# A change to a kernel

A Trainium2 kernel in Tile. Each change is traced through the code before it is run; then its result is given, and at the end why.

## The inputs

From the reference program:

~~~python
D_MODEL = 1024
BATCH = 1
SEQ = 256
DEPTH = 2
N_META = 16
BLOCK = 128
N_PAD = BLOCK - N_META
FOX_HEADS = 8
FOX_HEAD_DIM = D_MODEL // 16
FOX_WIDTH = FOX_HEADS * FOX_HEAD_DIM
GLA_HEADS = 4
GLA_WIDTH = D_MODEL // 2
GLA_DV = GLA_WIDTH // GLA_HEADS
GLA_DK = GLA_DV // 2
GLA_KWIDTH = GLA_HEADS * GLA_DK
GLA_GATE_RANK = 16
GLA_GATE_TEMP = 16.0
D_FF = ((8 * D_MODEL // 3 + 127) // 128) * 128
RMS_EPS = 1e-6
SPLIT_SIZES = (FOX_WIDTH, FOX_WIDTH, FOX_WIDTH, FOX_HEADS, GLA_KWIDTH, GLA_KWIDTH, GLA_WIDTH, GLA_GATE_RANK, GLA_WIDTH, D_MODEL, D_MODEL)
N_IN = 3 * FOX_WIDTH + FOX_HEADS + 2 * GLA_KWIDTH + 2 * GLA_WIDTH + GLA_GATE_RANK + 2 * D_MODEL
N_A_LAYERS = DEPTH // 2
N_B_LAYERS = DEPTH - N_A_LAYERS
MEM_TOKENS = 256
D_FF_2 = 2816
HEAD_DIM = 64
MEM_HEADS = 4
MEM_WIDTH = MEM_HEADS * HEAD_DIM
MLSTM_HEADS = 4
MLSTM_HEAD_DIM = 192
MLSTM_WIDTH = MLSTM_HEADS * MLSTM_HEAD_DIM
MLSTM_CHUNK = 128
CONV_WIDTH = 4
HEADS_PER_GROUP = 4
NUM_BUCKETS = 32
def setup_inputs(seed=0):
    out = dict(first_inputs(seed))
    for name, value in second_inputs(seed + 1).items():
        if name != "x":
            out[name + "_2"] = value
    return out
def setup_inputs(seed=0):
    import zlib
    import numpy as np
    out = dict(_drawn_inputs(seed))
    spreads = {}
    factors = {'g_gla_out': 2.799,
     'g_pre_ffn2': 3.656,
     'g_post_ffn2': 5.236,
     'ffn1_norm_2': 8.0,
     'ffn2_norm_2': 8.0,
     'mix_norm_2': 7.617,
     'mem_norm_2': 8.0,
     'mem_q_norm_2': 8.0,
     'mem_k_norm_2': 8.0,
     'a_h_norm_2': 41.966,
     'b_q_norm_2': 42.457,
     'kv_norm_2': 33.094,
     'kv_k_norm_2': 37.492,
     'rel_bias_2': 50.829}
    for name, (base, spread) in spreads.items():
        noise = np.random.default_rng([zlib.crc32(name.encode()), seed]).standard_normal(out[name].shape)
        drawn = base * np.exp(spread * noise) if base else spread * noise
        out[name] = __import__('jax').numpy.asarray(drawn.astype(out[name].dtype))
    for name, factor in factors.items():
        out[name] = (out[name] * factor).astype(out[name].dtype)
    return out
~~~

## The kernel

This version passes the check below. Parts that the changes do not touch are left out, as marked.

~~~python
import math
from contextlib import ExitStack
import numpy as np
import concourse.bass as bass
import concourse.tile as tile
from concourse import mybir
F32 = mybir.dt.float32
I32 = mybir.dt.int32
F32R = mybir.dt.float32r
AF = mybir.ActivationFunctionType
ALU = mybir.AluOpType
AX = mybir.AxisListType
D = 1024
KT = D // 128
SEQ = 256
META = 16
TM = META + SEQ
DFF = 2816
KF = DFF // 128
EPS = 1e-6
NEG = -1e30
LEVELS = (64, 32, 16, 8, 4, 2, 1)
DIL = ((128, 1), (512, 4), (2048, 16))
NB = 32
MAXD = 2048
HK = 383
CST = {"ident": (0, 128), "cmask": (128, 272), "tmask": (400, 128), "b64": (528, 2), "s192": (530, 24), "col": (554, 4)}
NCST = 558
GAINS = [(n, 2 * KT) for n in ("g_pre_ffn1", "g_post_ffn1", "g_pre_mix", "g_post_mix", "g_pre_ffn2", "g_post_ffn2")]
GAINS += [("g_gla_out", 8), ("b_alpha", 4), ("a_h_norm_2", 6), ("kv_norm_2", KT)]
GAINS += [(n, 2 * KT) for n in ("ffn1_norm_2", "ffn2_norm_2", "mix_norm_2", "mem_norm_2")] + [("a_conv_2", 48)]
HALF = [("mem_q_norm_2", 2), ("mem_k_norm_2", 2), ("b_q_norm_2", 1), ("kv_k_norm_2", 1)]
GCOL, NGAIN = {}, 0
# ... lines 34 to 38 left out
def laid_out(inputs):
    f = lambda a: np.ascontiguousarray(a)
    out = {n: f(inputs[n]) for n in INS}
    out["xT"] = f(np.concatenate([inputs["meta_tokens"], inputs["x"][0]]).T)
    out["memT"] = f(np.asarray(inputs["mem_2"])[0].T)
    cols = [np.reshape(inputs[n], (-1, 128)).T for n, _ in GAINS]
    cols += [np.tile(np.reshape(inputs[n], (-1, 64)).T, (2, 1)) for n, _ in HALF]
    out["gains"] = f(np.concatenate(cols, axis=1))
    return out
def t5_bucket(dist):
    e = NB // 2
    d_f = np.maximum(dist, 1).astype(np.float32)
    large = e + (np.log(d_f / np.float32(e)) / np.float32(math.log(MAXD / e)) * np.float32(NB - e)).astype(np.int32)
    large = np.minimum(large, NB - 1)
    return np.where(dist < e, dist, large)
# ... lines 54 to 84 left out
class Norm:
    def __init__(self, kern, T, gain=None, tag="x", ahead=0):
        self.kern, self.T, self.gain, self.tag, self.ahead = kern, T, gain, tag, ahead
        self.x, self.sum, self.n, self.rb, self.later, self.last = [None] * KT, None, 0, None, [], []
    def pair(self, k):
        return self.kern.pair(self.tag, self.T)
    def add(self, k, h):
        self.scaled(k, h)
        self.add_square(h)
    def scaled(self, k, h):
        kern, nc = self.kern, self.kern.nc
        g = kern.gain(self.gain, k)
        hi, lo = self.x[k] = self.pair(k)
        nc.scalar.activation(out=hi, in_=h, func=AF.Copy, scale=g)
        nc.vector.scalar_tensor_tensor(out=lo, in0=h, scalar=g, in1=hi.bitcast(F32), op0=ALU.mult, op1=ALU.subtract)
    def add_square(self, h):
        kern, nc = self.kern, self.kern.nc
        q = kern.square(h, self.T)
        self.n += 1
        if self.n > KT - self.ahead:
            self.last.append(q)
        elif self.n == 1:
            self.sum = q
        else:
            nc.vector.tensor_add(out=self.sum, in0=self.sum, in1=q)
    def raw(self):
# ... lines 111 to 113 left out
        bl = kern.blocks(self.T)
        p = kern.ps("pd")
        for j, t in enumerate((self.sum, *self.last)):
            for i, b in enumerate(bl):
                o = 96 if j and b == 144 else 0
                kern.mm(p[o:128, i:i + 1], t[:, b + o:b + 128], kern.col[:, 0:1], j == 0 and i == 0, j == len(self.last))
        r = kern.rstd_of(p[:, 0:len(bl)], len(bl))
        p = kern.ps("pd")[:, 0:self.T]
        kern.rows_to_bc(r, self.T, p)
        return p
    def r(self):
        if self.rb is None:
            p = self.raw()
            self.rb = self.kern.t("rb", [128, TM], 2)[:, 0:self.T]
            self.kern.nc.scalar.copy(out=self.rb, in_=p)
        return self.rb
PSUM = {"ps": 2, "pa": 2, "pb": 2, "pd": 2}
PAIRS = {"x": 8, "hid": 22, "r": 2}
SINGLES = {"h": 20, "t": 6, "u": 6, "uq": 2}
ROOM = {"av": (2048, 3), "ag": (2048, 3), "al": (2048, 2), "ak": (2048, 2), "fs": (1664, 2), "ft": (1536, 2),
        "fm": (2048, 1), "big": (8192, 2)}
class Kern:
    def __init__(self, ctx, tc, a, out, upto=99):
        self.tc, self.nc, self.a, self.out, self.upto = tc, tc.nc, a, out, upto
        pool = lambda name, bufs=1, **kw: ctx.enter_context(tc.tile_pool(name=name, bufs=bufs, **kw))
        self.wp = pool("wp", 2)
        self.hp = pool("hp", 4)
        self.cp = pool("cp")
        self.sp = pool("sp")
        self.tp = pool("tp", 2)
        self.pp = pool("pp", space=bass.MemoryType.PSUM)
        self.dp = pool("dp", 1, space=bass.MemoryType.DRAM)
        self.n = 0
        self.fill, self.block = False, 1
    def nm(self, s):
        self.n += 1
        return f"{s}_{self.n}"
    def ps(self, tag):
        return self.pp.tile([128, 512], F32, tag=tag, bufs=PSUM[tag], name=self.nm(tag))
    def pair(self, tag, T, dtype=F32R):
        t = self.sp.tile([128, 2, TM], dtype, tag=tag, bufs=PAIRS[tag], name=self.nm(tag))
        return t[:, 0, 0:T], t[:, 1, 0:T]
    def wide(self, tag, *shape):
        t = self.sp.tile([128, 2 * TM], F32, tag=tag, bufs=PAIRS[tag], name=self.nm(tag))
        return self.cut(t, shape)
    def s(self, tag, T=TM, p=128):
        return self.sp.tile([128, TM], F32, tag=tag, bufs=SINGLES[tag], name=self.nm(tag))[0:p, 0:T]
    def room(self, tag, *shape):
        size, bufs = ROOM[tag]
        return self.cut(self.sp.tile([128, size // 4], F32, tag=tag, bufs=bufs, name=self.nm(tag)), shape)
    def cut(self, t, shape):
        t = t[0:shape[0], 0:math.prod(shape[1:])]
        if len(shape) > 2:
            ax = "abc"[:len(shape) - 1]
            t = t.rearrange(f"p ({' '.join(ax)}) -> p {' '.join(ax)}", **dict(zip(ax, shape[1:])))
        return t
    def t(self, tag, shape, bufs=2, dtype=F32):
        return self.tp.tile(list(shape), dtype, tag=tag, bufs=bufs, name=self.nm(tag))
    def c(self, tag, shape, dtype=F32):
        return self.cp.tile(list(shape), dtype, tag=tag, name=tag)
    def wtile(self):
        return self.wp.tile([128, 2048], F32, tag="w", name=self.nm("w"))
    def load(self, w, k0, kn, c0, cw, dst=None):
        if dst is None:
            dst = self.wtile()[:, 0:kn * cw].rearrange("p (k c) -> p k c", k=kn)
        self.nc.sync.dma_start(out=dst, in_=w[k0 * 128:(k0 + kn) * 128, c0:c0 + cw].rearrange("(k p) c -> p k c", p=128))
        return dst
    def split_w(self, w, big=False, eng=None):
        k = w.shape[1]
        if big:
            t = self.room("big", 128, 2, KT, 128)[:, :, 0:k].bitcast(F32R)
            hi, lo = t[:, 0], t[:, 1]
        else:
            hi, lo = (self.hp.tile([128, KT, 128], F32R, tag=t, name=self.nm(t))[:, 0:k, :] for t in ("wh", "wl"))
        self.nc.scalar.copy(out=hi, in_=w)
        (eng or self.nc.vector).tensor_sub(out=lo, in0=w, in1=hi.bitcast(F32))
        return hi, lo
    def split(self, x, tag, flip=False):
        hi, lo = self.pair(tag, x.shape[1])
        v = u = lambda t: t
        if flip:
            u = lambda t: t.rearrange("p (b t) -> p b t", b=2)
            v = lambda t: u(t)[:, :, ::-1]
        self.nc.scalar.copy(out=v(hi), in_=u(x))
        self.nc.vector.tensor_sub(out=v(lo), in0=u(x), in1=v(hi.bitcast(F32)))
        return hi, lo
    def mm(self, ps, lhsT, rhs, start, stop):
        self.nc.tensor.matmul(ps, lhsT, rhs, start=start, stop=stop, skip_group_check=True)
    def rows(self, x):
        hi, lo = (t[0:x.shape[0]] for t in self.pair("r", x.shape[1]))
        self.nc.scalar.copy(out=hi, in_=x)
        self.nc.vector.tensor_sub(out=lo, in0=x, in1=hi.bitcast(F32))
        return hi, lo
    def row(self, n, i, m=128):
        return self.one[0:n, i:i + 1].to_broadcast([n, m])
    def spread(self, ps, sel, rows, cut, start, stop):
        hi, lo = rows
        self.mm(ps, sel, hi[:, cut], start, False)
        self.mm(ps, sel, lo[:, cut], False, stop)
    def mm3(self, ps, w, k, x, start, stop):
        (wh, wl), (xh, xl) = w, x
        self.mm(ps, wh[:, k, :], xh, start, False)
        self.mm(ps, wh[:, k, :], xl, False, False)
        self.mm(ps, wl[:, k, :], xh, False, stop)
    def tr(self, ps, x):
        p = x.shape[0]
        self.nc.tensor.transpose(ps, x, self.ident[0:p, 0:p])
    def linear(self, w, c0, nm, x, T, evac, first=False, big=True, tags=(), order=None):
        K = len(x)
        step = 2048 // (K * 128)
        wt = [None]
        def get(m):
            if m % step == 0:
                wt[0] = self.load(w, 0, K, c0 + m * 128, min(step, nm - m) * 128)
            return wt[0][:, :, m % step * 128:(m % step + 1) * 128]
        self.tiles(range(nm), get, x, T, evac, first, big, tags, order)
    def tiles(self, todo, get, x, T, evac, first=False, big=True, tags=(), order=None):
        K, n = len(x), 0
        if first:
            n = min(4, len(todo))
            ws = [self.split_w(get(m), big and i > 1, self.nc.gpsimd if i > 1 and self.block == 1 else None) for i, m in enumerate(todo[:n])]
            order = order or range(K)
            pss = [self.ps((("ps", "pa") if first is True else first)[i // 2])[:, 0:T] for i in range(n)]
            for k in order:
                for i in range(n):
                    self.mm3(pss[i], ws[i], k, x[k], k == order[0], k == order[-1])
            for i in range(n):
                evac(todo[i], pss[i])
        for i, m in enumerate(todo[n:]):
            with self.tc.high_priority(offset=200 if self.fill else 0):
                w = self.split_w(get(m), eng=self.nc.gpsimd if first and i < 2 else None)
            p = self.ps((tags + ("ps",) * len(todo))[i])[:, 0:T]
            for k in range(K):
                self.mm3(p, w, k, x[k], k == 0, k == K - 1)
            with self.tc.high_priority(offset=200 if self.fill else 0):
                evac(m, p)
    def small(self, parts, x, T):
        ws = self.wtile()[:, 0:KT * 128].rearrange("p (k c) -> p k c", k=KT)
        self.nc.gpsimd.memset(ws, 0.0)
        for c, ap in parts:
            n = ap.shape[1]
            self.nc.sync.dma_start(out=ws[:, :, c:c + n], in_=ap.rearrange("(k p) c -> p k c", p=128))
        w = self.split_w(ws)
        p = self.ps("ps")[:, 0:T]
        for k in range(KT):
            self.mm3(p, w, k, x[k], k == 0, k == KT - 1)
        return p
    def blocks(self, T):
        return [0, 128] if T == 256 else [0, 128, 144]
    def rsqrt(self, v, n):
        nc = self.nc
        t = lambda: self.t("rq", [128, 32], 6)[:, 0:n]
        stt = lambda o, i0, c, i1, op0: nc.vector.scalar_tensor_tensor(out=o, in0=i0, scalar=c, in1=i1, op0=op0, op1=ALU.mult)
        i = self.t("ri", [128, 32], 2, I32)[:, 0:n]
        nc.vector.tensor_scalar(out=i, in0=v.bitcast(I32), scalar1=-0.5, scalar2=float(0x5F1FFFF9), op0=ALU.mult, op1=ALU.add)
# ... lines 269 to 280 left out
    def rstd_of(self, p, n):
        v = self.t("rv", [128, 32], 2)[:, 0:n]
        self.nc.vector.tensor_scalar_add(v, p, EPS)
        return self.rsqrt(v, n)
    def rows_to_bc(self, r, T, ps):
        for i, b in enumerate(self.blocks(T)):
            o = 96 if b == 144 else 0
            self.nc.tensor.transpose(ps[:, b + o:b + 128], r[o:128, i:i + 1].to_broadcast([128 - o, 128]), self.ident[o:128, o:128])
    def square(self, x, T):
        q = self.s("t", T)
        self.nc.scalar.activation(out=q, in_=x, func=AF.Square)
        return q
    def gain(self, name, k):
        o = GCOL[name] + k
        return self.gains[:, o:o + 1]
    def times(self, y, ps, r, scale=None):
        r = r()
        if scale is None:
            self.nc.vector.tensor_mul(out=y, in0=ps, in1=r)
        else:
            self.nc.vector.scalar_tensor_tensor(out=y, in0=ps, scalar=scale, in1=r, op0=ALU.mult, op1=ALU.mult)
        return y
    def gate_up(self):
        return self.wtile().rearrange("p (k j c) -> p k j c", k=KT, j=2)
    def ffn(self, n, wg, wu, wd, T, evac, big=True, then=None, start=None):
        nc = self.nc
        x, r = n.x, n.r
        hid = [None] * KF
        pair = {}
        def done(i, p):
            m = i // 2
            pair[i % 2] = p
            if i % 2:
                g = self.times(self.s("t", T), pair[0], r)
                nc.scalar.activation(out=g, in_=g, func=AF.Silu)
                u = self.times(self.s("t", T), p, r)
                nc.vector.tensor_mul(out=u, in0=u, in1=g)
                hid[m] = self.split(u, "hid")
        wt = [None]
        def get(i):
            if i % 2 == 0:
                c0 = i // 2 * 128
                if start and i == 0:
                    wt[0] = start
                else:
                    wt[0] = self.gate_up()
                    self.load(wg, 0, KT, c0, 128, wt[0][:, :, 0, :])
                    self.load(wu, 0, KT, c0, 128, wt[0][:, :, 1, :])
            return wt[0][:, :, i % 2, :]
        self.tiles(range(2 * KF), get, x, T, done, start is None, big, ("pb", "pb"))
        for q in range(4):
            pss = [self.ps("ps")[:, 0:T] for _ in range(2)]
# ... lines 333 to 338 left out
            for m in range(2):
                evac(q * 2 + m, pss[m])
            if then and q < 2:
                then(q)
    def post(self, h, T, gname, half, gain):
        nc = self.nc
        ys, ny = [None] * KT, Norm(self, T, ahead=1)
        def evac(m, p):
            ny.add_square(p)
            ys[m] = self.s("h", T)
            nc.scalar.activation(out=ys[m], in_=p, func=AF.Copy, scale=self.gain(gname, m))
        def finish():
            r = ny.raw()
            new, n = [], Norm(self, T, gain)
            for k in range(KT):
                y = ys[k]
                if half:
                    nc.vector.scalar_tensor_tensor(out=y, in0=y, scalar=0.5, in1=r, op0=ALU.mult, op1=ALU.mult)
                else:
                    nc.vector.tensor_mul(out=y, in0=y, in1=r)
                nc.vector.tensor_add(out=y, in0=y, in1=h[k])
# ... lines 360 to 363 left out
        return evac, finish
    def resid(self, h, T, scale, gain):
        new, n = [None] * KT, Norm(self, T, gain)
        def evac(m, p):
            y = self.s("h", T)
            if scale == 1.0:
                self.nc.vector.tensor_add(out=y, in0=p, in1=h[m])
            else:
                self.nc.vector.scalar_tensor_tensor(out=y, in0=p, scalar=scale, in1=h[m], op0=ALU.mult, op1=ALU.add)
            new[m] = y
            if gain:
                n.add(m, y)
        return evac, new, n
# ... lines 377 to 400 left out
    def setup_late(self):
# ... lines 402 to 412 left out
        nc.vector.tensor_scalar_mul(self.bq, self.gain("b_q_norm_2", 0), 0.125)
    def to_tokens(self, xT, blocks, tag="av"):
        outs = []
        for b, n in blocks:
            p = self.ps("pb")
            w = len(xT) * 128
            for f, x in enumerate(xT):
                self.tr(p[0:n, f * 128:(f + 1) * 128], x[:, b:b + n])
            o = self.room(tag, 128, w)
            self.nc.vector.tensor_copy(out=o[0:n], in_=p[0:n, 0:w])
            outs.append(o[0:n])
        return outs
    def log_sig(self, *ze):
        nc = self.nc
        for z, e in ze:
            nc.vector.scalar_tensor_tensor(out=e, in0=z, scalar=-1.0, in1=z, op0=ALU.mult, op1=ALU.min)
            nc.scalar.activation(out=e, in_=e, func=AF.Exp)
        for z, e in ze:
            nc.scalar.activation(out=e, in_=e, func=AF.Ln, bias=1.0)
            nc.vector.scalar_tensor_tensor(out=e, in0=z, scalar=0.0, in1=e, op0=ALU.min, op1=ALU.subtract)
# ... lines 433 to 436 left out
            p = self.ps("pa")[0:META, 0:64].rearrange("q (h k) -> q h k", h=4)
# ... lines 438 to 450 left out
        p = self.ps("pb")
# ... lines 452 to 456 left out
    def fox(self, q, k, v, ncum, full):
        nc = self.nc
        vm, v0, v1 = self.to_tokens(v, ((0, META), (META, 128), (META + 128, 128)))
        T = TM if full else SEQ
# ... lines 461 to 471 left out
                p = self.ps("pa")
# ... lines 473 to 490 left out
                pt = self.ps("pb")
# ... lines 492 to 498 left out
                pm = self.ps("pb")[0:META, 0:128]
# ... lines 500 to 502 left out
            po = self.ps("pb")
# ... lines 504 to 528 left out
    def gla(self, q, k, la, full):
        nc = self.nc
        xo = META if full else 0
        two = lambda t: t.rearrange("p f x -> p (f x)")
# ... lines 533 to 548 left out
            p = self.ps("pd").rearrange("p (b f t) -> p b f t", b=2, f=2)
# ... lines 550 to 556 left out
                p = self.ps("pd")[0:META, 0:32].rearrange("p (f t) -> p f t", f=2)
# ... lines 558 to 560 left out
        E = AF.Exp
# ... lines 562 to 572 left out
            p = self.ps("pd")[0:META].rearrange("p (f t) -> p f t", f=2)
# ... lines 574 to 586 left out
            p = self.ps("pd")[:, 0:256].rearrange("p (f t) -> p f t", f=2)
# ... lines 588 to 596 left out
                p = self.ps("pd")[:, 0:256].rearrange("p (b f t) -> p b f t", b=2, f=2)
# ... lines 598 to 607 left out
                    p = self.ps("pd")[0:META, 0:16].rearrange("p (f t) -> p f t", f=2)
# ... lines 609 to 612 left out
    def gla_out(self, l, att, atm, v, gr, full):
        nc = self.nc
        T = TM if full else SEQ
# ... lines 616 to 618 left out
        ms = self.ps("pd")[:, 0:4 * len(bl)].rearrange("p (h b) -> p h b", h=4)
        os_ = []
        for h in range(4):
            hc = slice(h * 128, (h + 1) * 128)
            p = self.ps("pa")[:, 0:T]
# ... lines 624 to 633 left out
            os_.append(o)
        r = self.rstd_of(ms.rearrange("p h b -> p (h b)"), 4 * len(bl))
        outs = []
        for h in range(4):
            p = self.ps("pd")[:, 0:T]
            self.rows_to_bc(r[:, h * len(bl):(h + 1) * len(bl)], T, p)
            o = os_[h]
            nc.vector.scalar_tensor_tensor(out=o, in0=o, scalar=self.gain("g_gla_out", 4 * l + h), in1=p, op0=ALU.mult, op1=ALU.mult)
            nc.vector.tensor_mul(out=o, in0=o, in1=gr[h][:, 0:T])
            outs.append(self.split(o, "hid"))
        return outs
    def mixer1(self, l, h, n, full, gain):
        nc, a = self.nc, self.a
        x, r = n.x, n.r
        w = a["w_in"][l]
        xo = 0 if full else META
        T = TM - xo
        xs, rs = [(hi[:, xo:TM], lo[:, xo:TM]) for hi, lo in x], lambda: r()[:, xo:TM]
        def take(c0, dst, all_tokens=False, scale=None, func=None, first=False, tags=()):
            xx, rr, tt = (x, r, TM) if all_tokens else (xs, rs, T)
            def evac(m, p):
                y = self.times(dst[m][:, 0:tt], p, rr, scale)
                if func is not None:
                    nc.scalar.activation(out=y, in_=y, func=func)
            self.linear(w, c0, len(dst), xx, tt, evac, first, tags=tags)
        two = lambda n: [list(t) for t in zip(*[self.pair("hid", TM, F32) for _ in range(n)])]
        one = lambda n: [self.s("h") for _ in range(n)]
        fq, fk = two(4)
        take(512, fk, True, first=True)
        take(0, fq, scale=0.125, tags=("pb", "pb"))
        p = self.small(((0, w[:, 1536:1544]), (32, w[:, 2568:2584])), x, TM)
        wal = self.s("u", 256)[32:48]
        nc.sync.dma_start(out=wal, in_=a["w_alpha_up"][l])
        ga, ff, ls = self.s("u")[32:48], self.s("u")[0:8], self.s("u")[0:8]
        nc.vector.tensor_mul(out=ff, in0=p[0:8], in1=r()[0:8])
# ... lines 669 to 671 left out
        for f in range(2):
            p = self.ps("pd")[:, 0:TM]
            self.mm(p, wal[:, f * 128:(f + 1) * 128], ga, True, True)
            z = self.s("u")
            nc.vector.tensor_scalar_add(z, p, self.gain("b_alpha", 2 * l + f))
            zs.append((z, self.s("u")))
        self.log_sig((ff, ls), *zs)
# ... lines 679 to 683 left out
        o_fox = self.fox(fq, fk, fv, self.rows(ncum), full)
        gq, gk = two(2)
        take(1544, gq, scale=0.125)
        take(1800, gk, True)
# ... lines 688 to 691 left out
        take(2584, gr, func=AF.Silu)
        ma, mb = two(8)
        take(3096, ma, func=AF.Sigmoid)
        self.fill = False
        def ev_a(m, p):
            nc.vector.tensor_mul(out=ma[m][:, 0:T], in0=p, in1=ma[m][:, 0:T])
        self.linear(a["w_fox_o"][l], 0, 8, o_fox, T, ev_a)
        o_gla = self.gla_out(l, att, atm, gv, gr, full)
        take(4120, mb, func=AF.Sigmoid)
        ys = [None] * KT
        def ev_b(m, p):
            y = mb[m][:, 0:T]
            nc.vector.tensor_mul(out=y, in0=p, in1=y)
            nc.vector.tensor_add(out=y, in0=y, in1=ma[m][:, 0:T])
            ys[m] = self.split(y, "hid")
        self.linear(a["w_gla_o"][l], 0, 8, o_gla, T, ev_b)
        h = [t[:, xo:TM] for t in h]
        evac, finish = self.post(h, T, f"g_post_mix{l}", False, gain)
        self.linear(a["w_out"][l], 0, 8, ys, T, evac)
        return finish()
    def ffn1(self, h, nrm, T, n, l, gain, start=None, then=None):
        a = self.a
        gu = a[f"w_ffn{n}_gu"][l]
        evac, finish = self.post(h, T, f"g_post_ffn{n}{l}", True, gain)
        self.ffn(nrm, gu[:, 0:DFF], gu[:, DFF:2 * DFF], a[f"w_ffn{n}_down"][l], T, evac, start=start, then=then)
        return finish()
    def ffn2(self, h, nrm, n, l, gain, big=True, mem=False):
        a = self.a
        evac, new, nn = self.resid(h, SEQ, 0.5, gain)
        self.ffn(nrm, a[f"ffn{n}_w_gate_2"][l], a[f"ffn{n}_w_up_2"][l], a[f"ffn{n}_w_down_2"][l], SEQ, evac, big, (lambda q: self.mem_norm(l, q)) if mem else None)
        return new, nn
    def pick(self, n, i):
        t = self.s("uq", 128, n).bitcast(F32R)
        self.nc.gpsimd.tensor_copy(out=t.rearrange("p (j c) -> p j c", j=2), in_=self.ident[0:n, i:i + 2].unsqueeze(2).to_broadcast([n, 2, 64]))
        return t
    def head_norm(self, xs, gains, dst, flip=0):
        nc = self.nc
        n = len(xs)
        p = self.ps("pd")[:, 0:4 * n].rearrange("p (b h) -> p b h", b=2)
        for i, x in enumerate(xs):
            sq = self.square(x, SEQ)
            for b in range(2):
                self.mm(p[:, b, 2 * i:2 * i + 2], sq[:, b * 128:(b + 1) * 128], self.b64, True, True)
        r = self.rstd_of(p.rearrange("p b h -> p (b h)"), 4 * n)
        p = self.ps("pd")[0:2 * n, 0:SEQ]
        for b in range(2):
            self.tr(p[:, b * 128:(b + 1) * 128], r[:, b * 2 * n:(b + 1) * 2 * n])
        rT = self.rows(p)
        v = lambda t: t.rearrange("p (b t) -> p b t", b=2)
        for i, x in enumerate(xs):
            p = self.ps("pd")[:, 0:SEQ]
            self.spread(p, self.pick(2 * n, 2 * i), rT, slice(0, SEQ), True, True)
            y = v(dst[i])
            nc.vector.scalar_tensor_tensor(out=y[:, :, ::-1] if i < flip else y, in0=v(x), scalar=gains[i], in1=v(p), op0=ALU.mult, op1=ALU.mult)
    def mem_norm(self, l, part):
        if part == 0:
            self.mn = Norm(self, SEQ, f"mem_norm_2{l}")
            self.mn.pair = lambda k: self.room_pair(("ag", "ag", "ag", "al", "al", "ak", "ak", "av")[k])
        for k in range(4 * part, 4 * part + 4):
            m = self.s("u", SEQ)
            self.nc.sync.dma_start(out=m, in_=self.a["memT"][k * 128:(k + 1) * 128])
            self.mn.add(k, m)
        if part == 1:
            self.mn.r()
    def room_pair(self, tag):
        t = self.room(tag, 128, 2, SEQ).bitcast(F32R)
        return t[:, 0, :], t[:, 1, :]
    def memory(self, l, n):
        nc, a = self.nc, self.a
        r = n.r
        kv = [self.s("u", SEQ) for _ in range(4)]
        self.linear(a["w_mem_kv_2"][l], 0, 4, n.x, SEQ, lambda m, p: self.times(kv[m], p, r))
        kk = self.room("av", 128, 2, SEQ)
        kk = [kk[:, i, :] for i in range(2)]
        self.head_norm(kv[0:2], [self.gain("mem_k_norm_2", l)] * 2, kk)
        v = self.room("av", 128, 2, 256)
        for b in range(2):
            p = self.ps("pd")
            for f in range(2):
                self.tr(p[:, f * 128:(f + 1) * 128], kv[2 + f][:, b * 128:(b + 1) * 128])
            nc.vector.tensor_copy(out=v[:, b, :], in_=p[:, 0:256])
        return kk, v
    def mem_attention(self, q, k, v):
        nc = self.nc
        out = []
        for f in range(2):
            tts = []
            for hh in range(2):
                rs = slice(hh * 64, hh * 64 + 64)
                p = self.ps("pa").rearrange("p (b k) -> p b k", b=2)
                for b in range(2):
                    self.mm(p[:, b, :], q[f][rs, b * 128:(b + 1) * 128], k[f][rs], True, True)
                st = self.t("fst", [128, 4], 4)
                nc.vector.tensor_reduce(out=st[:, 0:2], in_=p, axis=AX.X, op=ALU.max, negate=True)
                s = self.room("al", 128, 2, 256)
                for b in range(2):
                    nc.scalar.activation(out=s[:, b, :], in_=p[:, b, :], func=AF.Exp, bias=st[:, b:b + 1], accum_out=st[:, 2 + b:3 + b])
                rd = self.t("frd", [128, 2], 4)
                nc.vector.reciprocal(out=rd, in_=st[:, 2:4])
                pt = self.ps("pb").rearrange("p (k t) -> p k t", k=2)
                for b in range(2):
                    nc.vector.tensor_scalar_mul(s[:, b, :], s[:, b, :], rd[:, b:b + 1])
                    for kb in range(2):
                        self.tr(pt[:, kb, b * 128:(b + 1) * 128], s[:, b, kb * 128:(kb + 1) * 128])
                tt = self.room("ak", 128, 2, 256)
                nc.vector.tensor_copy(out=tt, in_=pt)
                tts.append(tt)
            po = self.ps("pb")[:, 0:SEQ]
            for hh in range(2):
                rs = slice(hh * 64, hh * 64 + 64)
                hc = slice((2 * f + hh) * 64, (2 * f + hh + 1) * 64)
                for kb in range(2):
                    self.mm(po[rs], v[:, kb, hc], tts[hh][:, kb, :], kb == 0, kb == 1)
            out.append(self.split(po, "hid"))
        return out
    def value_tokens(self, vT):
        vt = self.room("big", 128, 2, 768)
        for b in range(2):
            for f0, fn in ((0, 4), (4, 2)):
                p = self.ps("pb")
                for f in range(fn):
                    self.tr(p[:, f * 128:(f + 1) * 128], vT[f0 + f][:, b * 128:(b + 1) * 128])
                self.nc.vector.tensor_copy(out=vt[:, b, f0 * 128:(f0 + fn) * 128], in_=p[:, 0:fn * 128])
        return vt
    def mixer_a(self, h, n, mem, gain):
        nc, a = self.nc, self.a
        T = SEQ
# ... lines 819 to 823 left out
        def ev_qk(m, p):
            y = self.times(self.s("t", T), p, r)
            c = qk[m]
            g = lambda j: self.gain("a_conv_2", 12 * j + m)
            nc.scalar.activation(out=c, in_=y, func=AF.Copy, scale=g(3))
            for j in range(3):
                n = 3 - j
                nc.vector.scalar_tensor_tensor(out=c[:, n:T], in0=y[:, 0:T - n], scalar=g(j), in1=c[:, n:T], op0=ALU.mult, op1=ALU.add)
            nc.scalar.activation(out=c, in_=c, func=AF.Silu)
        vT, qm = [self.s("h", T) for _ in range(6)], [self.s("h", T) for _ in range(2)]
        ev = {"qk": (0, ev_qk), "v": (1536, lambda m, p: self.times(vT[m], p, r)), "qm": (3080, lambda m, p: self.times(qm[m], p, r))}
        def pair(name, m0, tags=()):
            c0, f = ev[name]
            self.linear(w, c0 + m0 * 128, 2, x, T, lambda m, p: f(m0 + m, p), tags=tags)
        self.linear(w, 0, 4, x, T, ev_qk, True)
        pair("v", 0, ("pb", "pb"))
        for m, (name, m0) in zip((4, 6, 8, 10), (("v", 2), ("v", 4), ("qm", 0), (None, 0))):
            pair("qk", m)
            if name:
                pair(name, m0)
        p = self.small([(32 * j, w[:, 3072 + 4 * j:3076 + 4 * j]) for j in range(2)], x, T)
        row = lambda: self.s("u", T, 4)
        zi, zf = row(), self.s("u", T)[32:36]
        nc.vector.tensor_mul(out=zi, in0=p[0:4], in1=r()[0:4])
# ... lines 848 to 861 left out
        nM = self.rows(nM)
        p = self.ps("pb")[:, 0:16].rearrange("p (j b h) -> p j b h", j=2, b=2)
        for j, t in enumerate((u, m)):
            for bb in range(2):
                self.tr(p[:, j, bb, :], t[:, bb * 128:(bb + 1) * 128])
        um = self.t("um", [128, 2, 2, 4], 1)
        nc.vector.tensor_copy(out=um, in_=p)
        em = self.t("em", [128, 2, 4], 1)
        nc.scalar.activation(out=em, in_=um[:, 1], func=AF.Exp, scale=-1.0)
        qn = self.pair("hid", T, F32)
        self.head_norm(qm, [self.mq[:, 0:1]] * 2, qn)
        v = self.value_tokens(vT)
        om = self.mem_attention(qn, *mem)
        wts = []
        den = self.ps("pd")[:, 0:8].rearrange("p (b h) -> p b h", b=2)
        pieces = {0: ((0, 128, 0), (1, 64, 0)), 1: ((1, 64, 64), (2, 128, 0)), 2: ((3, 128, 0), (4, 64, 0)), 3: ((4, 64, 64), (5, 128, 0))}
        for hd in range(4):
            p = self.ps("pa")
            sel = self.row(4, hd)
            self.spread(p[:, 0:256], sel, nM, slice(0, 256), True, True)
            self.spread(p[:, 256:384], sel, nM, slice(128, 256), True, True)
            e = self.room("fs", 128, 384)
            for cs in (slice(0, 128), slice(256, 384)):
                nc.vector.tensor_add(out=p[:, cs], in0=p[:, cs], in1=self.tmask)
            nc.scalar.activation(out=e[:, 0:256], in_=p[:, 0:256], func=AF.Exp, bias=um[:, 0, 0, hd:hd + 1])
            nc.scalar.activation(out=e[:, 256:384], in_=p[:, 256:384], func=AF.Exp, bias=um[:, 0, 1, hd:hd + 1])
            p2 = self.ps("pb")
            for ks, ts, ps in ((slice(0, 128), slice(0, 256), slice(0, 256)), (slice(128, 256), slice(128, 256), slice(256, 384))):
                for j, (ft, cn, ro) in enumerate(pieces[hd]):
# ... lines 891 to 898 left out
        dd, dn, vv = (self.t(t, [128, 8], 1) for t in ("dd", "dn", "dv"))
        flat = lambda t: t.rearrange("p b h -> p (b h)")
        nc.vector.tensor_copy(out=dn, in_=flat(den))
        nc.vector.scalar_tensor_tensor(out=dd, in0=dn, scalar=-1.0, in1=dn, op0=ALU.mult, op1=ALU.max)
# ... lines 903 to 905 left out
        num = [t for _ in range(3) for t in self.pair("hid", T, F32)]
        msq = [self.ps("pd")[:, 0:4] for _ in range(2)]
        for ft in range(6):
            p = self.ps("pa")[:, 0:T]
            for hd in range(4):
                for f2, cn, ro in pieces[hd]:
# ... lines 912 to 922 left out
        nc.vector.tensor_mul(out=dd, in0=dd, in1=self.rsqrt(vv, 8))
        p = self.ps("pd")[0:4, 0:T]
        for bb in range(2):
            self.tr(p[:, bb * 128:(bb + 1) * 128], dd[:, bb * 4:bb * 4 + 4])
        sT = self.rows(p)
        so = [self.s("h", T) for _ in range(6)]
        self.linear(w, 2304, 6, x, T, lambda m, p: self.times(so[m], p, r))
        for t in so:
            nc.scalar.activation(out=t, in_=t, func=AF.Sigmoid)
        cat = []
        for ft, (ha, hb) in enumerate(((0, 0), (0, 1), (1, 1), (2, 2), (2, 3), (3, 3))):
            p = self.ps("pd")[:, 0:T]
            self.spread(p, self.row(4, ha) if ha == hb else self.pick(4, ha), sT, slice(0, T), True, True)
            o = num[ft]
            nc.vector.scalar_tensor_tensor(out=o, in0=o, scalar=self.gain("a_h_norm_2", ft), in1=p, op0=ALU.mult, op1=ALU.mult)
            nc.vector.tensor_mul(out=o, in0=o, in1=so[ft])
            cat.append(self.split(o, "hid"))
        cat += om
        evac, new, nn = self.resid(h, T, 1.0, gain)
        self.linear(a["a_w_out_2"][0], 0, 8, cat, T, evac)
        return new, nn
    def shared_kv(self, h, r):
        n = Norm(self, SEQ, "kv_norm_2", "hid")
        for k in range(KT):
            n.scaled(k, h[k])
        kv = [self.s("h", SEQ) for _ in range(12)]
        self.linear(self.a["w_kv_2"], 0, 12, n.x, SEQ, lambda m, p: self.times(kv[m], p, r))
        k = self.room("big", 128, 6, SEQ)
        k = [k[:, i, :] for i in range(6)]
        self.head_norm(kv[0:6], [self.gain("kv_k_norm_2", 0)] * 6, k)
        return k, self.value_tokens(kv[6:12])
    def rel_bias(self):
        nc, a = self.nc, self.a
        rel = self.c("rel", [NB, 12])
        nc.sync.dma_start(out=rel, in_=a["rel_bias_2"])
        self.scr = self.dp.tile([12, HK], F32, name="scr")
        for g in range(3):
            hot, vec = self.room("ft", NB, HK), self.room("fs", 4, HK)
            nc.sync.dma_start(out=hot, in_=a["c_hot"][:, g * HK:(g + 1) * HK])
            nc.sync.dma_start(out=vec, in_=a["c_off"][:, g * HK:(g + 1) * HK])
            p = self.ps("pd")[0:4, 0:HK]
            self.mm(p, rel[:, 4 * g:4 * g + 4], hot, True, True)
            nc.vector.tensor_add(out=vec, in0=p, in1=vec)
            nc.sync.dma_start(out=self.scr[4 * g:4 * g + 4], in_=vec)
    def bias(self, h):
        b = self.room("ag", 128, 256)
        ap = self.scr[:]
        self.nc.sync.dma_start(out=b, in_=bass.AP(tensor=ap.tensor, offset=ap.offset + h * HK, ap=[[1, 128], [1, 256]]))
        return b
    def mixer_b(self, h, n, k, v, gain):
        nc, a = self.nc, self.a
        T = SEQ
        x, r = n.x, n.r
        q = [self.s("h", T) for _ in range(8)]
        st = self.t("bst", [128, 12, 2], 1)
        den = self.t("bden", [128, 12, 2], 1)
        ss = []
        cut = (slice(0, 256), slice(256, 384))
        def queries(m0, **kw):
            self.linear(a["b_w_q_2"][0], m0 * 128, 4, x, T, lambda m, p: self.times(q[m0 + m], p, r), **kw)
        def scores(qn, f0, heads):
            for hd in heads:
                rs, f = slice((hd % 2) * 64, (hd % 2) * 64 + 64), hd // 2
                p = self.ps("pa")
                self.mm(p[:, 0:256], qn[f - f0][rs, 128:256], k[f][rs, 0:256], True, True)
                self.mm(p[:, 256:384], qn[f - f0][rs, 0:128], k[f][rs, 0:128], True, True)
                s = self.wide("hid", 128, 384)
                bias = self.bias(hd)
                for j in range(2):
                    nc.vector.tensor_tensor_reduce(out=s[:, cut[j]], in0=p[:, cut[j]], in1=bias[:, j * 128:256], scale=1.0, scalar=-3e38, op0=ALU.add, op1=ALU.max, accum_out=st[:, hd, j:j + 1])
                nm = self.t("fnm", [128, 2], 4)
                nc.vector.tensor_scalar_mul(nm, st[:, hd, :], -1.0)
                for j in range(2):
                    nc.scalar.activation(out=s[:, cut[j]], in_=s[:, cut[j]], func=AF.Exp, bias=nm[:, j:j + 1], accum_out=den[:, hd, j:j + 1])
                ss.append(s)
        r()
        queries(0, first=True, big=False)
        qa = [t for _ in range(2) for t in self.pair("hid", T, F32)]
        self.head_norm(q[0:4], [self.bq] * 4, qa, 4)
        queries(4, tags=("pb", "pb"))
        qb = [t for _ in range(2) for t in self.pair("x", T, F32)]
        self.head_norm(q[4:8], [self.bq] * 2 + [self.mq[:, 1:2]] * 2, qb, 2)
        scores(qa, 0, range(8))
        scores(qb, 4, range(8, 12))
        mem = self.memory(1, self.mn)
        om = self.mem_attention(qb[2:4], *mem)
        lse = self.t("blse", [128, 12, 2], 1)
        nc.scalar.activation(out=lse, in_=den, func=AF.Ln)
        nc.vector.tensor_add(out=lse, in0=lse, in1=st)
        g3 = lambda t: t.rearrange("p (g h) b -> p g (h b)", g=3)
        top = self.t("btop", [128, 8], 1)
        nc.vector.tensor_max(out=top, in0=g3(lse)[:, 0], in1=g3(lse)[:, 1])
        nc.vector.tensor_max(out=top, in0=top, in1=g3(lse)[:, 2])
        nc.vector.tensor_sub(out=g3(lse), in0=g3(lse), in1=top.unsqueeze(1).to_broadcast([128, 3, 8]))
        nc.scalar.activation(out=lse, in_=lse, func=AF.Exp)
        nc.vector.tensor_add(out=top, in0=g3(lse)[:, 0], in1=g3(lse)[:, 1])
        nc.vector.tensor_add(out=top, in0=top, in1=g3(lse)[:, 2])
        nc.vector.reciprocal(out=top, in_=top)
        nc.vector.reciprocal(out=den, in_=den)
        nc.vector.tensor_mul(out=den, in0=den, in1=lse)
        nc.vector.tensor_mul(out=g3(den), in0=g3(den), in1=top.unsqueeze(1).to_broadcast([128, 3, 8]))
        cat = []
        for f in range(6):
            po = self.ps("pa")[:, 0:T]
            for hh in range(2):
                hd = 2 * f + hh
                rs, hc = slice(hh * 64, hh * 64 + 64), slice(hd * 64, (hd + 1) * 64)
                s = ss[hd]
                for j in range(2):
                    nc.vector.tensor_scalar_mul(s[:, cut[j]], s[:, cut[j]], den[:, hd, j:j + 1])
                pt = self.ps("pb")
                self.tr(pt[:, 0:128], s[:, 256:384])
                self.tr(pt[:, 128:256], s[:, 0:128])
                self.tr(pt[:, 256:384], s[:, 128:256])
                tt = self.room("ft", 128, 384)
                nc.vector.tensor_copy(out=tt, in_=pt[:, 0:384])
                self.mm(po[rs, 0:256], v[:, 0, hc], tt[:, 0:256], True, False)
                self.mm(po[rs, 128:256], v[:, 1, hc], tt[:, 256:384], False, True)
            cat.append(self.split(po, "hid", True))
        cat += om
        evac, new, nn = self.resid(h, T, 1.0, gain)
        self.linear(a["b_w_out_2"][0], 0, 8, cat, T, evac, ("ps", "pd"), False, order=(6, 7, 0, 1, 2, 3, 4, 5))
        return new, nn
    def store(self, h, off=0):
        for k in range(KT):
            self.nc.sync.dma_start(out=self.out[k * 128:(k + 1) * 128], in_=h[k][:, off:off + SEQ])
    def run(self):
        upto = self.upto
# ... lines 1051 to 1056 left out
        for l in range(2):
            nxt = "g_pre_ffn11" if l == 0 else "ffn1_norm_20"
            T2 = SEQ if l else TM
            for f in (lambda h, n: self.ffn1(h, n, TM, 1, l, f"g_pre_mix{l}", None if l else self.start), lambda h, n: self.mixer1(l, h, n, l == 0, f"g_pre_ffn2{l}"), lambda h, n: self.ffn1(h, n, T2, 2, l, nxt, then=(lambda q: self.mem_norm(0, q)) if l else None)):
                if step == upto:
                    return self.store(h, META if h[0].shape[1] == TM else 0)
                h, n = f(h, n)
                if step == 0:
                    self.setup_late()
                step += 1
        mem = self.memory(0, self.mn)
        if upto == 6:
            return self.store(h)
# ... lines 1070 to 1072 left out
        if upto == 7:
            return self.store(h)
        h, n = self.mixer_a(h, n, mem, "ffn2_norm_20")
        if upto == 8:
            return self.store(h)
# ... lines 1078 to 1087 left out
INS = [
    "w_in", "w_alpha_up", "b_f", "w_fox_o", "w_gla_o", "w_out", "w_ffn1_gu", "w_ffn1_down", "w_ffn2_gu", "w_ffn2_down",
    "ffn1_w_gate_2", "ffn1_w_up_2", "ffn1_w_down_2", "ffn2_w_gate_2", "ffn2_w_up_2", "ffn2_w_down_2", "w_mem_kv_2",
    "a_w_in_2", "a_gate_bias_2", "a_w_out_2", "b_w_q_2", "b_w_out_2", "w_kv_2", "rel_bias_2",
]
def build(nc, shapes, upto=99):
    args = {n: nc.dram_tensor(f"in_{n}", s, mybir.dt.from_np(d), kind="ExternalInput").ap() for n, (s, d) in shapes.items()}
    out = nc.dram_tensor("out", (D, SEQ), F32, kind="ExternalOutput").ap()
    with tile.TileContext(nc) as tc, ExitStack() as ctx:
        Kern(ctx, tc, args, out, upto).run()
def kernel(**inputs):
    import concourse.bacc as bacc
    from concourse.bass_utils import run_bass_kernel_spmd
    nc = bacc.Bacc("TRN2", target_bir_lowering=False, num_devices=1)
    arrays = laid_out(inputs)
    arrays.update(shape_constants())
    build(nc, {n: (v.shape, v.dtype) for n, v in arrays.items()})
    r = run_bass_kernel_spmd(nc, [{f"in_{n}": v for n, v in arrays.items()}], core_ids=[0])
    return np.ascontiguousarray(r.results[0]["out"].T)[None]
~~~

## The check

Each version is built for the chip and then run in the instruction-level simulator with its race detector on. The run must end, and the outputs must be finite and agree with the reference within bounds. A version can fail by a data race, a semaphore race, a deadlock, NaN or inf, wrong values, a read of memory that it has not written, or a refusal by the build. The simulator fills memory that was never written with NaN and refuses most reads of bytes that still belong to an earlier tile. Tile gives a tile its slot at its first write; tiles of one tag take their slots in the order in which the code first writes them, while other ready work may be reordered; a deadlock over slots is found when the kernel is built.

## Change 1, to the kernel above

~~~diff
--- before.py
+++ after.py
@@ -219,14 +219,18 @@
         p = x.shape[0]
         self.nc.tensor.transpose(ps, x, self.ident[0:p, 0:p])
     def linear(self, w, c0, nm, x, T, evac, first=False, big=True, tags=(), order=None):
-        K = len(x)
+        self.tiles(range(nm), self.columns(w, c0, nm, len(x)), x, T, evac, first, big, tags, order)
+    def columns(self, w, c0, nm, K):
         step = 2048 // (K * 128)
         wt = [None]
         def get(m):
             if m % step == 0:
                 wt[0] = self.load(w, 0, K, c0 + m * 128, min(step, nm - m) * 128)
             return wt[0][:, :, m % step * 128:(m % step + 1) * 128]
-        self.tiles(range(nm), get, x, T, evac, first, big, tags, order)
+        return get
+    def single(self, w, c0, nm, x, T, evac):
+        get = self.columns(w, c0, nm, len(x))
+        return lambda m, tag: self.tiles([m], get, x, T, evac, tags=(tag,))
     def tiles(self, todo, get, x, T, evac, first=False, big=True, tags=(), order=None):
         K, n = len(x), 0
         if first:
@@ -757,20 +761,26 @@
         t = self.room(tag, 128, 2, SEQ).bitcast(F32R)
         return t[:, 0, :], t[:, 1, :]
     def memory(self, l, n):
+        tile, rest = self.memory_parts(l, n)
+        for m in range(4):
+            tile(m, "ps")
+        return rest()
+    def memory_parts(self, l, n):
         nc, a = self.nc, self.a
         r = n.r
         kv = [self.s("u", SEQ) for _ in range(4)]
-        self.linear(a["w_mem_kv_2"][l], 0, 4, n.x, SEQ, lambda m, p: self.times(kv[m], p, r))
-        kk = self.room("av", 128, 2, SEQ)
-        kk = [kk[:, i, :] for i in range(2)]
-        self.head_norm(kv[0:2], [self.gain("mem_k_norm_2", l)] * 2, kk)
-        v = self.room("av", 128, 2, 256)
-        for b in range(2):
-            p = self.ps("pd")
-            for f in range(2):
-                self.tr(p[:, f * 128:(f + 1) * 128], kv[2 + f][:, b * 128:(b + 1) * 128])
-            nc.vector.tensor_copy(out=v[:, b, :], in_=p[:, 0:256])
-        return kk, v
+        def rest():
+            kk = self.room("av", 128, 2, SEQ)
+            kk = [kk[:, i, :] for i in range(2)]
+            self.head_norm(kv[0:2], [self.gain("mem_k_norm_2", l)] * 2, kk)
+            v = self.room("av", 128, 2, 256)
+            for b in range(2):
+                p = self.ps("pd")
+                for f in range(2):
+                    self.tr(p[:, f * 128:(f + 1) * 128], kv[2 + f][:, b * 128:(b + 1) * 128])
+                nc.vector.tensor_copy(out=v[:, b, :], in_=p[:, 0:256])
+            return kk, v
+        return self.single(a["w_mem_kv_2"][l], 0, 4, n.x, SEQ, lambda m, p: self.times(kv[m], p, r)), rest
     def mem_attention(self, q, k, v):
         nc = self.nc
         out = []
@@ -965,10 +975,14 @@
             nc.vector.tensor_add(out=vec, in0=p, in1=vec)
             nc.sync.dma_start(out=self.scr[4 * g:4 * g + 4], in_=vec)
     def bias(self, h):
-        b = self.room("ag", 128, 256)
+        if h % 4 == 3:
+            return self.two[:, 1]
+        n = 1 + h % 4 // 2
+        b = self.room("fm" if n == 2 else "fs", 128, n, 256)
         ap = self.scr[:]
-        self.nc.sync.dma_start(out=b, in_=bass.AP(tensor=ap.tensor, offset=ap.offset + h * HK, ap=[[1, 128], [1, 256]]))
-        return b
+        self.nc.sync.dma_start(out=b, in_=bass.AP(tensor=ap.tensor, offset=ap.offset + h * HK, ap=[[1, 128], [HK, n], [1, 256]]))
+        self.two = b
+        return b[:, 0]
     def mixer_b(self, h, n, k, v, gain):
         nc, a = self.nc, self.a
         T = SEQ
@@ -978,8 +992,6 @@
         den = self.t("bden", [128, 12, 2], 1)
         ss = []
         cut = (slice(0, 256), slice(256, 384))
-        def queries(m0, **kw):
-            self.linear(a["b_w_q_2"][0], m0 * 128, 4, x, T, lambda m, p: self.times(q[m0 + m], p, r), **kw)
         def scores(qn, f0, heads):
             for hd in heads:
                 rs, f = slice((hd % 2) * 64, (hd % 2) * 64 + 64), hd // 2
@@ -995,16 +1007,24 @@
                 for j in range(2):
                     nc.scalar.activation(out=s[:, cut[j]], in_=s[:, cut[j]], func=AF.Exp, bias=nm[:, j:j + 1], accum_out=den[:, hd, j:j + 1])
                 ss.append(s)
+        w, ev = a["b_w_q_2"][0], lambda m, p: self.times(q[m], p, r)
         r()
-        queries(0, first=True, big=False)
+        self.linear(w, 0, 4, x, T, ev, True, False)
         qa = [t for _ in range(2) for t in self.pair("hid", T, F32)]
         self.head_norm(q[0:4], [self.bq] * 4, qa, 4)
-        queries(4, tags=("pb", "pb"))
+        query = self.single(w, 512, 4, x, T, lambda m, p: ev(4 + m, p))
+        query(0, "pb")
+        query(1, "pb")
+        for i in range(2):
+            scores(qa, 0, (2 * i, 2 * i + 1))
+            query(2 + i, "pa")
         qb = [t for _ in range(2) for t in self.pair("x", T, F32)]
         self.head_norm(q[4:8], [self.bq] * 2 + [self.mq[:, 1:2]] * 2, qb, 2)
-        scores(qa, 0, range(8))
-        scores(qb, 4, range(8, 12))
-        mem = self.memory(1, self.mn)
+        tile, rest = self.memory_parts(1, self.mn)
+        for i in range(4):
+            scores(qa if i < 2 else qb, 0 if i < 2 else 4, (4 + 2 * i, 5 + 2 * i))
+            tile(i, "pa")
+        mem = rest()
         om = self.mem_attention(qb[2:4], *mem)
         lse = self.t("blse", [128, 12, 2], 1)
         nc.scalar.activation(out=lse, in_=den, func=AF.Ln)
~~~

### Trace

1. The diff, hunk by hunk.
   - `linear` hands its loader to a new `columns(w, c0, nm, K)`. New `single` returns a callable that runs `tiles([m], ..., tags=(tag,))`. Tags: `w`, `wh`, `wl` and a chosen PSUM tag.
   - `memory` becomes a wrapper over `memory_parts`, which returns a per-tile callable and `rest`. Tags named in their own bodies: `u`, `av`, `pd`, and `ps` or the caller's tag.
   - `bias` leaves `ag` for `fs` (2 slots) and `fm` (1 slot). It fetches heads 2 and 3 of each group of four in one DMA and keeps the tile in `self.two`.
   - `mixer_b`: `queries` is replaced by a `linear` and `query(i, tag)`. Scores, queries and memory tiles are interleaved, with `pa` for queries 2 and 3 and for all memory tiles.

2. `columns` with K = 8: step = 2048 // 1024 = 2. For `query`, c0 = 512, nm = 4. m = 0 loads columns 512:768, m = 1 takes the upper half of that tile, m = 2 loads 768:1024, m = 3 takes its upper half. The old call had c0 = 4*128 = 512, so the columns are identical. Is `wt[0]` kept between separate calls? `single` calls `columns` once, outside the lambda, so one closure serves all four calls. Weight tile 2 is loaded at `query(2)` and read at `query(3)`, with only scores between, and `scores` takes no `w` tile. Memory tiles load only after `query(3)`. Nothing is evicted while needed.

3. `tiles([m], ...)` with `first=False`: n = 0, `todo[0:]` is a one-element list, and `(tags + ("ps",) * 1)[0]` is the given tag. Evacuation receives the true m. For `query` it is `ev(4 + m, p)`, writing q[4]..q[7]; the first `linear` writes q[0]..q[3]. Each group starts with `k == 0` and stops with `k == 7` in its own bank, so every group sets its own start flag. The positional `True, False` in the first `linear` land on `first` and `big`, as the old keywords did.

4. `bias`, index arithmetic. `1 + h % 4 // 2` parses as 1 + ((h % 4) // 2).
   - h = 0: n = 1, `fs`, shape [128, 1, 256], 1024 of 1664 bytes.
   - h = 1: n = 1, `fs`.
   - h = 2: n = 2, `fm`, [128, 2, 256] = 2048 bytes, exactly its size.
   - h = 3: `self.two[:, 1]`.
   - Middle, h = 6: a new `fm` tile; h = 7 reads its second half. Last, h = 10 and 11 do the same.
   
   Do heads 4 or 5 spoil `self.two`? They overwrite it, but head 6 sets it again before head 7. The score calls run (0,1), (2,3), (4,5), (6,7), (8,9), (10,11), so every odd-half read directly follows its load.

5. Source addresses. Element [p, j, c] reads scr[h*383 + j*383 + p + c]. For j = 1 that is the old pattern of head h + 1. The largest index, at h = 10, is 3830 + 383 + 127 + 255 = 4595, and the scratch holds 12*383 = 4596 elements. The repeated reads are on the source side, which is harmless. The destination puts partitions in dim 0 and names every element once. The Trainium skill's DMA page asks exactly that of an SBUF-side pattern. `b[:, 0]` and `self.two[:, 1]` are [128, 256], so `bias[:, 0:256]` and `bias[:, 128:256]` match score widths 256 and 128.

6. Can `fm`, with one slot, deadlock or be overwritten early? Head 2's tile is read by the reductions of heads 2 and 3. Head 6's DMA is its next writer and must follow the release, which depends on all accessors, including those reached through `self.two`. Heads 2 and 3 need nothing from head 6, so there is no cycle. `fs` runs heads 0, 1, 4, 5, 8, 9 over two slots; each tile dies at its own reduction. Earlier `fs` users, such as `e` in `mixer_a`, finish without anything from `mixer_b`.

7. The memory norm occupies three `ag`, two `al`, two `ak` and one `av` slot until the last memory matmul. Does interleaving make a score wait on a later memory tile? Bias no longer takes `ag`, so scores need only `pa`, `hid`, `fs` or `fm`, and small statistics. That matters now: `pa` first writes run head 4, head 5, tile 0, head 6, head 7, tile 1, and so on. A score waiting on `ag` would have waited for tile 3, which sits behind it in `pa`. The move out of `ag` removes that edge. `rest` takes two `av` slots beside the norm's one, three in all. `mem_attention` takes `al` and `ak` after tile 3 in program order.

8. PSUM `pa`, two slots: head 0, head 1, query 2, head 2, head 3, query 3, head 4, head 5, tile 0, through head 11, tile 3. Each score bank is released after its two reductions, each query or memory bank after `times`. None is held across another allocation. Score matmuls from row ranges 0:64 and 64:128 go to separate tiles, and reuse waits for evacuation, so different row tiles do not write one bank concurrently.

9. SBUF lifetimes. `hid` first writes remain qa (2), ss (12), om (2), cat (6), and qa dies after head 7: 22 slots serve. All eight `x` slots may hold `n.x`; its final readers are `query(3)`'s matmuls, traced before qb is first written. qb is written before heads 8 to 11. The i < 2 cases use qa with f = 2, 3. The rest use qb with f - f0 = 0, 1; qb[2:4] goes to attention. `kv` uses four of six `u` slots, and scores take none. The rb tiles of `mn` and the mixer's norm fit two slots.

10. Names and earlier state. Local `tile` shadows the module only inside `memory` and `mixer_b`, where the module is not used. `rest` closes over `nc`, `kv`, `l`. Each `kv[m]` is written by tiles 0..3 before `rest` reads it. The l = 1 memory norm is made in omitted lines of `run`; nothing in `mixer_b` creates it, so calling `memory_parts` earlier inside that body sees the same object.

11. Weighing. No fault was met. The riskiest new access is head h + 1's read of the shared `fm` tile; it is closed by the stride `[HK, n]`, the in-order score calls and the release depending on both heads. The next risk, memory tiles queued in `pa` behind scores, is closed by bias leaving `ag`. The forecast is a pass, with residual risk in the omitted lines.

Verdict before the run: it passes the check (chance of passing: 91 in 100).

### Result

The version passed the check.

## Why change 1 passed

A near version deadlocked:

~~~text
DeadlockException: Deadlock detected!
Tile ag_3928_24830 (needed by I-24831, InstDMACopy from kernel.py::980) is waiting for a slot of tag 'ag' of pool 'sp' (bufs=3); all of that tag's slots are held by ag_3759_23913, ag_3762_23920, ag_3765_23928.
Tile uq_3970_24991 (needed by I-24992, InstTensorCopy from kernel.py::729) is waiting for a slot of tag 'uq' of pool 'sp' (bufs=2); all of that tag's slots are held by uq_3966_24979, uq_3968_24985.
Tile pa_3937_24856 (needed by I-24857, InstMatmult from kernel.py::201) is waiting for a slot of tag 'pa' of pool 'pp' (bufs=2); all of that tag's slots are held by pa_3926_24826, pa_3930_24838.
[cut]
~~~

From that version to this one:

~~~diff
--- before.py
+++ after.py
@@ -976,8 +976,12 @@
             nc.sync.dma_start(out=self.scr[4 * g:4 * g + 4], in_=vec)
     def bias(self, h):
-        b = self.room("ag", 128, 256)
+        if h % 4 == 3:
+            return self.two[:, 1]
+        n = 1 + h % 4 // 2
+        b = self.room("fm" if n == 2 else "fs", 128, n, 256)
         ap = self.scr[:]
-        self.nc.sync.dma_start(out=b, in_=bass.AP(tensor=ap.tensor, offset=ap.offset + h * HK, ap=[[1, 128], [1, 256]]))
-        return b
+        self.nc.sync.dma_start(out=b, in_=bass.AP(tensor=ap.tensor, offset=ap.offset + h * HK, ap=[[1, 128], [HK, n], [1, 256]]))
+        self.two = b
+        return b[:, 0]
     def mixer_b(self, h, n, k, v, gain):
         nc, a = self.nc, self.a
~~~

The riskiest place is the tag order around the `pa` banks. `mem_norm` keeps the memory norm's pairs in `("ag", "ag", "ag", "al", "al", "ak", "ak", "av")`, so all three `ag` slots stay held until memory tile 3 has read them. The change gives queries 2 and 3 and all memory tiles the tag `pa`, behind score tiles in first-write order.

In the near version, `b = self.room("ag", 128, 256)` made each score wait for an `ag` slot. The message shows this: `ag_3928_24830`, needed by a DMA copy, finds the slots held by `ag_3759_23913`, `ag_3762_23920` and `ag_3765_23928`, likely the norm's. `pa_3937_24856` then waits on `pa_3926_24826` and `pa_3930_24838`, likely the banks of heads 0 and 1, with query 2 behind them. The slots free only after tile 3, which is later still in `pa`. The `uq` wait is likely a by-product.

Now `self.room("fm" if n == 2 else "fs", 128, n, 256)` removes that edge. The kernel before the change also used `ag` for bias. There, the memory tiles drew `ps` banks, so they could run ahead of the waiting scores. The deciding rule, first writes in tag order with other ready work free to move, is the stated Tile rule. The build-time deadlock gives no program for a chip.

The trace in hindsight. Step 7 decided it: it names the three `ag` slots, the `pa` order and the removed edge, which is the near version's deadlock. In step 8, "None is held across another allocation" is true only of other `pa` tiles: a score bank is held while its `hid` tile and its bias tile take their slots, and the near version deadlocked on exactly such a wait. Recounted: largest source index 3830 + 383 + 127 + 255 = 4595 against 12*383 = 4596 elements; `hid` 2 + 12 + 2 + 6 = 22; `av` 1 + 2 = 3; `fm` 2*256*4 = 2048 bytes. Steps 7 and 10 rest on left-out lines of `run` for when the second memory norm is made; the `ag` holders in the message support that it precedes the scores. The pass settles the doubts about the single `fm` slot and the shared bias tile in the simulator. Behaviour on a chip: not run.

To carry over. When work that frees a tag's slots is moved to a PSUM tag shared with work that needs those slots, follow the first-write order of both tags and check that no earlier holder of the shared tag waits for a slot that only later work releases.
